# A change to a kernel

A Trainium2 kernel in Tile. Each change is traced through the code before it is run; then its result is given, and at the end why.

## The inputs

From the reference program:

~~~python
D_MODEL = 1024
BATCH = 1
SEQ = 512
DEPTH = 2
N_MIXERS = 2
N_GLA = (DEPTH + 1) // 2
N_NSA = DEPTH // 2
NORM_EPS = 1e-6
ROPE_THETA = 10000.0
NEG = -1e30
BIG = 1e9
GLA_HEADS = 4
GLA_DK = D_MODEL // 2 // GLA_HEADS
GLA_DV = D_MODEL // GLA_HEADS
GLA_QK = GLA_HEADS * GLA_DK
GLA_V = GLA_HEADS * GLA_DV
GLA_GATE_RANK = 16
GLA_GATE_NORMALIZER = 16.0
GLA_CHUNK = 64
GLA_IN = 2 * GLA_QK + GLA_V + GLA_GATE_RANK + GLA_V
NSA_HEADS = 16
NSA_GROUPS = 4
NSA_HPG = NSA_HEADS // NSA_GROUPS
NSA_DH = D_MODEL // NSA_HEADS
NSA_Q = NSA_HEADS * NSA_DH
NSA_KV = NSA_GROUPS * NSA_DH
CMP_BLOCK = 32
CMP_STRIDE = 16
CMP_HIDDEN = 256
SEL_BLOCK = 64
SEL_TOP = 16
WINDOW = 512
Q_BLOCK = 64
NSA_IN = NSA_Q + 6 * NSA_KV + 3 * NSA_HEADS + NSA_Q
DEPTH_2 = 1
N_HEADS = 16
HEAD_DIM = D_MODEL // N_HEADS
D_ATTN = N_HEADS * HEAD_DIM
BLOCK_Q = 128
SB_SCALE = HEAD_DIM ** -0.5
POOL_WINDOWS = (2, 4, 8, 16)
N_POOL_GROUPS = len(POOL_WINDOWS)
D_POOL = D_MODEL
IN_COLS = sum(SPLITS)
def setup_inputs(seed=0):
    out = dict(first_inputs(seed))
    for name, value in second_inputs(seed + 1).items():
        if name != "x":
            out[name + "_2"] = value
    return out
def setup_inputs(seed=0):
    import zlib
    import numpy as np
    out = dict(_drawn_inputs(seed))
    spreads = {}
    factors = {'gla_b_gk': 7.328,
     'nsa_b_gate': 8.0,
     'nsa_pe_k': 8.0,
     'nsa_pe_v': 2.81,
     'norm_gain_2': 8.0,
     'b_ada_2': 8.0,
     'pool_scale_2': 8.0}
    for name, (base, spread) in spreads.items():
        noise = np.random.default_rng([zlib.crc32(name.encode()), seed]).standard_normal(out[name].shape)
        drawn = base * np.exp(spread * noise) if base else spread * noise
        out[name] = __import__('jax').numpy.asarray(drawn.astype(out[name].dtype))
    for name, factor in factors.items():
        out[name] = (out[name] * factor).astype(out[name].dtype)
    return out
~~~

## The kernel

This version passes the check below. Parts that the changes do not touch are left out, as marked.

~~~python
import math
from contextlib import ExitStack
import numpy as np
import concourse.bass as bass
import concourse.tile as tile
from concourse import mybir
from concourse.masks import make_identity
from concourse._compat import with_exitstack
F32 = mybir.dt.float32
F32R = mybir.dt.float32r
BF16 = mybir.dt.bfloat16
I32 = mybir.dt.int32
AF = mybir.ActivationFunctionType
ALU = mybir.AluOpType
AX = mybir.AxisListType
P = 128
T = 512
D = 1024
KC = D // P
NB = T // P
EPS = 1e-6
NEG = -1e30
WINDOWS = (2, 4, 8, 16)
def nsa_steps(q_at, z_at):
    seq = [("q", 0), ("p", 0), ("cmp", 0)]
    for n in range(16):
        if n < 15:
            seq.append(("p", n + 1))
        seq.append(("pv", n))
        for g in range(4):
            if g < 3 and n == 4 * g + q_at:
                seq.append(("q", g + 1))
            if n == 4 * g + 3 and g < 3:
                seq.append(("cmp", g + 1))
            if n == min(4 * g + z_at, 15):
                seq.append(("z", g))
    return seq
SB_SLOTS = (
    ((0, 0), (("q", 1, 0), ("q", 1, 1))),
    ((0, 1), (("k", 1, 0), ("k", 1, 1))),
    ((1, 0), (("za", 0, 0), ("za", 0, 1), ("q", 2, 0))),
    ((1, 1), (("q", 2, 1), ("k", 2, 0), ("k", 2, 1))),
    ((2, 0), (("v", 2, 0), ("v", 2, 1), ("q", 3, 0))),
    ((2, 1), (("q", 3, 1), ("k", 3, 0), ("k", 3, 1))),
    ((3, 0), (("v", 3, 0), ("v", 3, 1), ("za", 1, 0))),
    ((3, 1), (("za", 1, 1), ("za", 2, 0), ("za", 2, 1))),
    (None, (("za", 3, 0), ("za", 3, 1))),
    (None, (("u", 0, 0), ("u", 0, 1))),
)
Z_FIRST = ((0, 0), (0, 1), (2, 1), (3, 0), (3, 1))
BANKS = {"pj": 2, "sc": 3, "tr": 2, "pv": 1}
BND = ((0, 2), (1, 3))
NSA_STEPS = nsa_steps(2, 7)
VEC = {}
_n = 0
for _name, _w in (("pre0", 8), ("post0", 8), ("pre1", 8), ("post1", 8), ("gain2", 8), ("pscale", 8),
# ... lines 57 to 59 left out
NVEC = _n
@with_exitstack
def tile_kernel(ctx, tc, xT, pos, vecs, w_gla, w_glr, w_gk, w_gla_out, w_nsa, w_tok, w_nsa_out, b_gate,
                pe_k, pe_v, ck1, cv1, ck2, cv2, cvec, w_ada, w_in2, pool_w, w_ba, w_bb, w_o2, out, dbg=None):
    nc = tc.nc
    V, S, G, TE = nc.vector, nc.scalar, nc.gpsimd, nc.tensor
    cp = ctx.enter_context(tc.tile_pool(name="consts", bufs=1))
    wp = ctx.enter_context(tc.tile_pool(name="weights", bufs=2))
    dp = ctx.enter_context(tc.tile_pool(name="dram", bufs=1, space=bass.MemoryType.DRAM))
    ps = ctx.enter_context(tc.tile_pool(name="psum", bufs=2, space=bass.MemoryType.PSUM))
    def f32(ap):
        return ap.bitcast(F32)
    def f32r(ap):
        return ap.bitcast(F32R)
    def dump(name, ap):
        if dbg is not None and name in dbg:
            nc.sync.dma_start(dbg[name], ap)
    S.preload_act_table_set("natural_log_exp_and_others")
    x = cp.tile([P, KC, T], F32, name="x")
    vec = cp.tile([P, NVEC], F32, name="vec")
    nc.sync.dma_start(vec, vecs)
    def load_x(c, t0):
        nc.sync.dma_start(x[:, c:c + 2, t0:t0 + 256], xT[:, c:c + 2, t0:t0 + 256])
    def vc(name, i=0):
        o = VEC[name][0] + i
        return vec[:, o:o + 1]
    ones = cp.tile([P, P], F32, name="ones")
    V.memset(ones, 1.0)
    ident = cp.tile([P, P], F32, name="ident")
    make_identity(nc, ident)
    ident_b = cp.tile([P, P], BF16, name="ident_b")
    V.tensor_copy(ident_b, ident)
    neg = cp.tile([P, P], BF16, name="neg")
    negs = cp.tile([P, P], BF16, name="negs")
# ... lines 94 to 97 left out
    hH = cp.tile([P, KC, T], F32R, name="hH")
    hL = cp.tile([P, KC, T], F32R, name="hL")
    mod = cp.tile([P, 24], F32, name="mod")
    norms = ctx.enter_context(ExitStack())
    npl = norms.enter_context(tc.tile_pool(name="norms", bufs=1, side="right"))
    def open_norms():
        nonlocal npl
        npl = norms.enter_context(tc.tile_pool(name="norms", bufs=1, side="right"))
    def load_unit(src, u, n=256, pool=None):
        hi = (pool or wp).tile([P, KC, n], F32R, tag="wh", name="w_hi")
        lo = (pool or wp).tile([P, KC, n], F32R, tag="wl", name="w_lo")
        h = n // 2
        for j in range(2):
            raw = wp.tile([P, KC, h], F32, tag="wr", name="w_raw", bufs=2)
            nc.sync.dma_start(raw, src[2 * u + j])
            s = slice(j * h, j * h + h)
            S.copy(hi[:, :, s], raw)
            V.tensor_sub(lo[:, :, s], raw, f32(hi[:, :, s]))
        return hi, lo
    ORDER = [(w_gla, u) for u in (8, 0, 2, 5, 6, 1, 3, 9, 10)]
    ORDER += [(w_gla_out, 0), (w_gla_out, 1), None, (w_tok, 0), (w_tok, 1)]
    ORDER += [(w_nsa, u) for u in (4, 7, 5, 6)]
    ORDER += [(w_nsa, st_[1] + (8 if st_[0] == "z" else 0)) for st_ in NSA_STEPS if st_[0] in ("q", "z")]
    ORDER += [(w_nsa_out, 0), (w_nsa_out, 1), None]
    ORDER += [(w_in2, 8), (w_in2, 9), None]
    base = {"q": 0, "k": 4, "v": 8, "za": 12, "u": 16}
    ORDER += [(w_in2, base[kd_] + g_) for _, prs_ in SB_SLOTS for kd_, g_, j_ in prs_ if j_ == 0]
    ORDER += [(w_in2, u) for u in (17, 20, 18, 21, 19, 22, 23)]
# ... lines 126 to 130 left out
    def prefetch(depth=1):
        while len(ahead) < depth and ORDER and ORDER[0]:
            o_ = ORDER.pop(0)
            ahead.append((o_, load_unit(*o_, n=280 if o_[0] is w_tok else 256)))
    def unit(src, u):
        prefetch()
        o_, t_ = ahead.pop(0)
        assert o_[0] is src and o_[1] == u
        prefetch()
        return t_
    def go_on():
        ORDER.pop(0)
        prefetch()
    def psum(tag):
        return ps.tile([P, 512], F32, tag=tag, name="ps_" + tag, bufs=BANKS[tag])
    def proj_feat(unit, j, p, aH, aL, m=P, t0=0, tn=T):
        wh, wl = unit
        s = slice(j * P, j * P + m)
        ts = slice(t0, t0 + tn)
        for k in range(KC):
            TE.matmul(p[:m, :tn], wh[:, k, s], aH[:, k, ts], start=(k == 0), stop=False)
            TE.matmul(p[:m, :tn], wh[:, k, s], aL[:, k, ts], start=False, stop=False)
            TE.matmul(p[:m, :tn], wl[:, k, s], aH[:, k, ts], start=False, stop=(k == KC - 1))
    def feat_pieces(unit, j, p, aH, aL):
        wh, wl = unit
        s = slice(j * P, j * P + P)
        for k in range(KC):
            TE.matmul(p, wh[:, k, s], aH[:, k], start=(k == 0), stop=False)
            TE.matmul(p, wh[:, k, s], aL[:, k], start=False, stop=False)
            TE.matmul(p, wl[:, k, s], aH[:, k], start=False, stop=(k == KC - 1))
            if k % 2:
                yield
    def tok_pieces(unit, tb, p, n, aH, aL):
        wh, wl = unit
        s = slice(tb * P, tb * P + P)
        for k in range(KC):
            TE.matmul(p[:, :n], aH[:, k, s], wh[:, k, :n], start=(k == 0), stop=False)
            TE.matmul(p[:, :n], aH[:, k, s], wl[:, k, :n], start=False, stop=False)
            TE.matmul(p[:, :n], aL[:, k, s], wh[:, k, :n], start=False, stop=(k == KC - 1))
            if k % 4 == 3:
                yield
    def proj_feats(jobs, aH, aL, t0, tn):
        ts = slice(t0, t0 + tn)
        for k in range(KC):
            for (wh, wl), j, p in jobs:
                s = slice(j * P, j * P + P)
                TE.matmul(p[:, :tn], wh[:, k, s], aH[:, k, ts], start=(k == 0), stop=False)
                TE.matmul(p[:, :tn], wh[:, k, s], aL[:, k, ts], start=False, stop=False)
                TE.matmul(p[:, :tn], wl[:, k, s], aH[:, k, ts], start=False, stop=(k == KC - 1))
    def proj_toks(jobs, aH, aL):
        for k in range(KC):
            for (wh, wl), tb, p, n in jobs:
                s = slice(tb * P, tb * P + P)
                TE.matmul(p[:, :n], aH[:, k, s], wh[:, k, :n], start=(k == 0), stop=False)
                TE.matmul(p[:, :n], aH[:, k, s], wl[:, k, :n], start=False, stop=False)
                TE.matmul(p[:, :n], aL[:, k, s], wh[:, k, :n], start=False, stop=(k == KC - 1))
    HALVES = (0, 256)
    def rsqrt(v, n):
        y = npl.tile([P, 4], F32, tag="rsy", name="rsy", bufs=2)[:, :n]
        t = npl.tile([P, 4], F32, tag="rst", name="rst", bufs=2)[:, :n]
        h = npl.tile([P, 4], F32, tag="rsh", name="rsh", bufs=2)[:, :n]
        V.tensor_scalar(t.bitcast(I32), v.bitcast(I32), 1, None, op0=ALU.logical_shift_right)
        V.tensor_scalar(y.bitcast(I32), t.bitcast(I32), -1, 0x5F3759DF, op0=ALU.mult, op1=ALU.add)
        V.tensor_scalar(h, v, -0.5, None, op0=ALU.mult)
        for _ in range(3):
            V.tensor_mul(t, y, y)
            V.tensor_mul(t, t, h)
            V.scalar_tensor_tensor(y, t, 1.5, y, op0=ALU.add, op1=ALU.mult)
        return y
    class Squares:
        def __init__(self, tag, pool_adds=()):
            self.tag = tag
            self.pool_adds = pool_adds
            self.acc = npl.tile([P, 256], F32, tag="acc" + tag, name="acc", bufs=2)
        def add(self, c, src, **kw):
            if c == 0:
                S.activation(self.acc, src, AF.Square, **kw)
                return
            q = npl.tile([P, 256], F32, tag="sq" + self.tag, name="sq", bufs=2)
            S.activation(q, src, AF.Square, **kw)
            (G if c in self.pool_adds else V).tensor_add(self.acc, self.acc, q)
        def rstd(self):
            p = psum("tr")
            for b in range(2):
                TE.matmul(p[:, b:b + 1], self.acc[:, b * P:(b + 1) * P], ones[:, 0:1], start=True, stop=True)
            v = npl.tile([P, 2], F32, tag="rsv", name="rsv", bufs=2)
            V.tensor_scalar(v, p[:, 0:2], 1.0 / D, EPS, op0=ALU.mult, op1=ALU.add)
            return rsqrt(v, 2)
    def spread(y):
        r = psum("tr")
        for b in range(2):
            d = npl.tile([P, P], F32, tag="rsd", name="rsd", bufs=2)
            V.tensor_scalar(d, ident, y[:, b:b + 1], None, op0=ALU.mult)
            TE.matmul(r[:, b * P:(b + 1) * P], ones, d, start=True, stop=True)
        return r[:, :256]
    def split_h(c, ts, tmp):
        S.copy(hH[:, c, ts], tmp)
        V.tensor_sub(hL[:, c, ts], tmp, f32(hH[:, c, ts]))
    def scaled_split(c, ts, gain):
        S.activation(hH[:, c, ts], x[:, c, ts], AF.Copy, scale=gain)
        V.scalar_tensor_tensor(hL[:, c, ts], x[:, c, ts], gain, f32(hH[:, c, ts]), op0=ALU.mult, op1=ALU.subtract)
    rc = cp.tile([P, NB], F32, name="rc")
    rT = cp.tile([P, T], F32, name="rT")
    def row_scales(t0, sq):
        y = sq.rstd()
        V.tensor_copy(rc[:, t0 // P:t0 // P + 2], y)
        S.copy(rT[:, t0:t0 + 256], spread(y))
    def reload(pool, src, c, ts):
        r = pool.tile([P, 2, 256], F32, tag="xr", name="xr", bufs=2)
        nc.sync.dma_start(r, src[:, c:c + 2, ts])
        return r
    def boundary(wsrc, gain, xsrc, gain2, mods=None, keep=None):
        for t0 in HALVES:
            for c in range(KC):
                split_h(c, slice(t0, t0 + 256), x[:, c, t0:t0 + 256])
        with tc.tile_pool(name="wout", bufs=2) as pool:
            us = [unit(wsrc, u) for u in range(2)] + [load_unit(wsrc, u, pool=pool) for u in (2, 3)]
            go_on()
            def out(t0, sq, m0):
                ts = slice(t0, t0 + 256)
                jobs = [(us[m // 2], m % 2, psum("sc") if m0 % 4 else psum("pj")) for m in range(m0, m0 + 2)]
                proj_feats(jobs, hH, hL, t0, 256)
                for m in range(m0, m0 + 2):
                    p = jobs[m - m0][2]
                    sq.add(m, p[:, :256])
                    S.activation(x[:, m, ts], p[:, :256], AF.Copy, scale=vc(gain, m))
            def post(t0, sq):
                ts = slice(t0, t0 + 256)
                r = spread(sq.rstd())
                sq = Squares("x")
                for c in range(KC):
                    if c % 2 == 0:
                        xo = reload(pool, xsrc, c, ts)
                    tmp = npl.tile([P, 256], F32, tag="ntmp", name="ptmp", bufs=2)
                    V.tensor_mul(tmp, x[:, c, ts], r)
                    (G if c % 2 else V).tensor_add(x[:, c, ts], xo[:, c % 2], tmp)
                    if mods is None:
                        scaled_split(c, ts, vc(gain2, c))
                    sq.add(c, x[:, c, ts])
                if keep is not None:
                    nc.sync.dma_start(keep[:, :, ts], x[:, :, ts])
                return sq
            def pre(t0, sq):
                if mods is None:
                    row_scales(t0, sq)
                    return
                ts = slice(t0, t0 + 256)
                r = spread(sq.rstd())
                for c in range(KC):
                    tmp = npl.tile([P, 256], F32, tag="ntmp", name="ntmp", bufs=2)
                    V.tensor_mul(tmp, x[:, c, ts], r)
                    S.activation(tmp, tmp, AF.Identity, scale=mods[0][:, c:c + 1], bias=mods[1][:, c:c + 1])
                    split_h(c, ts, tmp)
# ... lines 284 to 287 left out
            for i in range(4):
                if i == BND[mods is None][0]:
                    sqx = post(0, sqo)
                if i == BND[mods is None][1]:
                    pre(0, sqx)
                out(256, sqo2, 2 * i)
            sqx = post(256, sqo2)
        if mods is None:
            return lambda: pre(256, sqx)
        pre(256, sqx)
    OFF = [0, 128, 384, 768]
    BOTH = (((0,), (1,)), ((0,), (1,)), ((0, 1),), ((0, 1),))
    def turned(pool, ws, kb, es):
        n = T - kb * P
        pt = psum("tr")
        for j, e in enumerate(es):
            for qb in range(kb, NB):
                o = j * n + (qb - kb) * P
                TE.transpose(pt[:, o:o + P], ws[e][:, OFF[qb] + kb * P:OFF[qb] + (kb + 1) * P], ident)
        m = len(es) * n
        ph = pool.tile([P, T], F32R, tag="PTh", name="PTh", bufs=2)
        pl = pool.tile([P, T], F32R, tag="PTl", name="PTl", bufs=2)
        S.copy(ph[:, :m], pt[:, :m])
        V.tensor_sub(pl[:, :m], pt[:, :m], f32(ph[:, :m]))
        return [(e, (ph[:, j * n:(j + 1) * n], pl[:, j * n:(j + 1) * n])) for j, e in enumerate(es)]
    trig = ExitStack()
    tpl = trig.enter_context(tc.tile_pool(name="trig", bufs=1))
    cosT = tpl.tile([P, T], F32, name="cosT")
    sinT = tpl.tile([P, T], F32, name="sinT")
    def rope_tables(after):
        with tc.tile_pool(name="rope", bufs=1) as rp:
            pi_ = rp.tile([P, T], I32, name="pos_i")
            nc.sync.dma_start(pi_, pos.partition_broadcast(P))
            ang = rp.tile([P, T], F32, name="ang")
# ... lines 322 to 324 left out
            MAGIC = 12582912.0
# ... lines 326 to 329 left out
            LIM = 3.1415925
            for dst, quarter in ((sinT, 0.0), (cosT, 0.25)):
                kk = rp.tile([P, T], F32, tag="kk", name="kk")
# ... lines 333 to 335 left out
                rr = rp.tile([P, T], F32, tag="rr", name="rr")
# ... lines 337 to 345 left out
    amul = cp.tile([P, 8], F32, name="amul")
    def ada_steps(ap_, after):
        cb = ap_.tile([P, D], F32, name="cb")
# ... lines 349 to 351 left out
        for j in range(24):
            wt = ap_.tile([P, D], F32, tag="wada", name="wada", bufs=2)
# ... lines 354 to 365 left out
    with tc.tile_pool(name="gla", bufs=1) as gp:
        w_hi = wp.tile([P, KC, 272], F32R, tag="wh", name="w_hi")
        w_lo = wp.tile([P, KC, 272], F32R, tag="wl", name="w_lo")
        raws = [wp.tile([P, KC, 136], F32, tag="wr", name="w_raw", bufs=2) for _ in range(2)]
# ... lines 370 to 384 left out
        wgk = gp.tile([16, 512], F32, name="wgk")
        nc.sync.dma_start(wgk, w_gk)
        keep = gp.tile([P, 8, 64], F32, name="keep")
        G.memset(keep, 1.0)
        G.memset(keep[:, :, 0:1], 0.0)
        glrT = gp.tile([16, T], F32, name="glrT")
        GV = [gp.tile([P, NB, 256], F32, tag="gv", name="gv", bufs=2) for h in range(2)]
# ... lines 392 to 395 left out
        uz0 = load_unit(w_gla, 7, pool=early.enter_context(tc.tile_pool(name="gla_first", bufs=1)))
        prefetch()
        def gla_v(h, uv, gv, tbs, then=lambda: None):
# ... lines 399 to 402 left out
            for _, tb, pv, _ in jobs:
                V.tensor_scalar(gv[:, tb], pv[:, :256], rc[:, tb:tb + 1], None, op0=ALU.mult)
                if h == 0:
                    gl = gp.tile([P, 16], F32, tag="gl", name="gl", bufs=2)
# ... lines 407 to 420 left out
        AT = [gp.tile([P, P], F32, name="aT%d" % i) for i in range(2)]
        for t_ in AT:
            G.memset(t_[64:128, 0:64], 0.0)
        B = {}
        def gla_decay(h):
            pu = psum("sc")
            TE.matmul(pu, wgk[:, h * P:(h + 1) * P], glrT, start=True, stop=True)
            e1 = gp.tile([P, T], F32, tag="e1", name="e1", bufs=2)
# ... lines 429 to 431 left out
            ls = gp.tile([P, T], F32, tag="ls", name="ls", bufs=2)
            V.tensor_scalar(ls, pu, vc("bgk", h), 0.0, op0=ALU.add, op1=ALU.min)
            V.tensor_sub(ls, ls, e1)
            b = gp.tile([P, 8, 64], F32, tag="b", name="b", bufs=4)
# ... lines 436 to 439 left out
        ON = {}
        def gla_q(h, uq):
            b = B[h]
            ex = gp.tile([P, T], F32, tag="ex", name="ex", bufs=2)
# ... lines 444 to 447 left out
            qe = gp.tile([P, NB, 3, 64], F32, tag="qe", name="qe", bufs=2)
# ... lines 449 to 453 left out
            dec = gp.tile([P, NB, 2], F32, tag="dec", name="dec", bufs=2)
            S.activation(dec.rearrange("p a b -> p (a b)"), b[:, :, 63], AF.Exp, scale=1.0 / 16)
            V.tensor_mul(qe[:, :, 2], qe[:, :, 0], dec[:, :, 0:1].to_broadcast([P, NB, 64]))
            db = gp.tile([P, NB], F32, tag="db", name="db", bufs=2)
            V.tensor_mul(db, dec[:, :, 0], dec[:, :, 1])
            return qe, dec, db
        def gla_k(h, uk, dec):
            b = B[h]
            ex2 = gp.tile([P, T], F32, tag="ex", name="ex2", bufs=2)
            S.activation(ex2, b.rearrange("p c i -> p (c i)"), AF.Exp, scale=-1.0 / 16)
            G.tensor_mul(ex2, ex2, rT)
            ex3 = gp.tile([P, 8, 64], F32, tag="ex3", name="ex3", bufs=2)
# ... lines 466 to 471 left out
            kk = gp.tile([P, NB, 3, 64], F32, tag="kk", name="kk", bufs=2)
            kb = gp.tile([P, NB, 2, 64], F32, tag="kb", name="kb", bufs=2)
# ... lines 474 to 479 left out
        def gla_z(h, uz=None):
            uz = uz or unit(w_gla, 7 + h)
            for j in range(2):
                pz = psum("pj")
                proj_feat(uz, j, pz, hH, hL)
                V.tensor_mul(gz[:, 2 * h + j], pz, rT)
        def gla_core(h, gv):
            qe, dec, db = HQ[h]
            kk, kb = HK[h]
            St = gp.tile([P, 256], F32, tag="St", name="St", bufs=2)
            on = gp.tile([P, NB, 256], F32, tag="on", name="on", bufs=4)
            ss = gp.tile([P, NB], F32, tag="ss", name="ss", bufs=2)
            for a in range(NB):
# ... lines 493 to 505 left out
                scr = gp.tile([P, 256], F32, tag="scr", name="scr", bufs=2)
                S.activation(scr, po[:, :256], AF.Square, accum_out=ss[:, a:a + 1])
                V.tensor_copy(on[:, a], po[:, :256])
                if a < NB - 1:
                    pt = psum("tr")
                    TE.transpose(pt[:, :P], kb[:, a].rearrange("p b i -> p (b i)"), ident)
                    kt = gp.tile([P, P], F32, tag="kt", name="kt", bufs=2)
# ... lines 513 to 515 left out
                    Sn = gp.tile([P, 256], F32, tag="St", name="St", bufs=2)
# ... lines 517 to 526 left out
        def gla_gate(h):
            on = ON[h]
            zz = gz[:, 2 * h:2 * h + 2].rearrange("p a t -> p (a t)")
            S.activation(zz, zz, AF.Silu)
            for j in range(2):
                pt = psum("tr")
                for a in range(NB):
                    TE.transpose(pt[:, a * P:(a + 1) * P], on[:, a, j * P:(j + 1) * P], ident)
                c = 2 * h + j
                V.scalar_tensor_tensor(gz[:, c], pt, vc("hnorm", j), gz[:, c], op0=ALU.mult, op1=ALU.mult)
# ... lines 537 to 543 left out
        steps = ada_steps(adas.enter_context(tc.tile_pool(name="ada", bufs=1)), gz[:, 3, T - 1:T])
        def ada(n):
            for _ in range(n):
                next(steps, None)
        HQ, HK = {}, {}
        for g in range(2):
# ... lines 550 to 562 left out
            if g == 0:
                for h in (0, 1):
                    gla_gate(h)
                for h in (2, 3):
                    gv = gp.tile([P, NB, 256], F32, tag="gv", name="gv", bufs=2)
# ... lines 568 to 580 left out
    x1d = dp.tile([P, KC, T], F32, name="x1d")
    rest = boundary(w_gla_out, "post0", xT, "pre1", keep=x1d)
    dump("x1", x[:])
    with tc.tile_pool(name="nsa", bufs=1) as gp:
        bg = gp.tile([P, 48], F32, name="bg")
        nc.sync.dma_start(bg, b_gate.partition_broadcast(P))
        cmask = gp.tile([P, NB, 32], F32, name="cmask")
# ... lines 588 to 590 left out
        rv = gp.tile([P, 1], F32, name="rv")
        G.memset(rv, 1.0)
        G.affine_select(rv, rv, pattern=[[0, 1]], compare_op=ALU.is_ge, fill=0.0, base=-31, channel_multiplier=1)
        K2 = gp.tile([P, 4, 2, T], F32R, name="K2")
        kcm = gp.tile([P, 2, 4, P], F32, name="kcm")
        G.memset(kcm, 0.0)
        vv = gp.tile([P, NB, 2, 4, 2, 64], F32R, name="vv")
        vcm = gp.tile([P, 4, 4, 2, 64], F32R, name="vcm")
        G.memset(f32(vcm[:]), 0.0)
        gates = gp.tile([P, NB, 48], F32, name="gates")
# ... lines 601 to 622 left out
        def rope(p1, p2):
            r1 = gp.tile([P, T], F32, tag="r1", name="r1")
            r2 = gp.tile([P, T], F32, tag="r2", name="r2")
            tm = gp.tile([P, T], F32, tag="rtm", name="rtm", bufs=2)
            V.tensor_mul(r1, p1, cosT)
            tm2 = gp.tile([P, T], F32, tag="rtm", name="rtm2", bufs=2)
            V.tensor_mul(tm2, p1, sinT)
            V.tensor_mul(tm, p2, sinT)
            V.tensor_mul(r2, p2, cosT)
            V.tensor_sub(r1, r1, tm)
            V.tensor_add(r2, r2, tm2)
            return r1, r2
        def stack(r1, r2, i):
            t_ = gp.tile([64, T], F32, tag="stk", name="stk", bufs=2)
            for n, r in enumerate((r1, r2)):
                nc.sync.dma_start(t_[32 * n:32 * n + 32], r[32 * i:32 * i + 32])
            return t_
        def rope_unit(i):
            u = unit(w_nsa, i)
            p1 = psum("pj")
            proj_feat(u, 0, p1, hH, hL)
            p2 = psum("pj")
            proj_feat(u, 1, p2, hH, hL)
            return rope(p1, p2)
        with tc.tile_pool(name="cmp", bufs=1) as xp:
            def load_w1(src, m):
                t_ = xp.tile([P, 16, P], F32, tag="cw1", name="cw1", bufs=2)
                nc.sync.dma_start(t_, src[m])
                return t_
            w1k = [load_w1(ck1, m) for m in range(2)]
            STK = []
            for which, ped in enumerate((pe_k, pe_v)):
                st = xp.tile([P, 4, T], F32, tag="cst", name="cst", bufs=1)
# ... lines 656 to 667 left out
                pe = xp.tile([P, 16], F32, tag="pe", name="pe", bufs=2)
                nc.sync.dma_start(pe, ped)
                stp = xp.tile([P, 16, 4, 31], F32, tag="csp", name="csp", bufs=2)
# ... lines 671 to 675 left out
            def compress(which, w1s, w2d):
                stp = STK[which]
                hid = xp.tile([P, 2, 4, 32], F32, tag="hid", name="hid", bufs=2)
# ... lines 679 to 686 left out
                w2 = xp.tile([P, 2, 256 if which == 0 else 64], F32, tag="cw2%d" % which, name="cw2")
# ... lines 688 to 717 left out
        with tc.tile_pool(name="nsa_at", bufs=1) as tp:
            QS = {}
            QL = [tp.tile([P, T], F32R, name="Q2s%d" % i) for i in range(4)]
            for t_ in QL:
                G.memset(f32(t_[64:128]), 0.0)
            def nsa_q(g):
                r1, r2 = rope_unit(g)
                Q = []
# ... lines 726 to 728 left out
                sc = tp.tile([P, T], F32, tag="cmp", name="csc", bufs=3)
                S.copy(sc, pc)
                for i in range(4):
                    t_ = stack(r1, r2, i)
                    q = tp.tile([P, T], F32R, tag="Q2", name="Q2", bufs=4)
# ... lines 734 to 739 left out
            def nsa_cmp(g):
# ... lines 741 to 744 left out
                Pc = tp.tile([P, NB, 4, 32], F32, tag="cmp", name="Pc", bufs=3)
# ... lines 746 to 749 left out
                st1 = tp.tile([P, 16], F32, tag="st1", name="st1")
# ... lines 751 to 753 left out
                st2 = tp.tile([P, NB, 4], F32, tag="st2", name="st2")
# ... lines 755 to 764 left out
                PcH = tp.tile([P, T], F32R, tag="cmp", name="PcH", bufs=3)
                S.copy(PcH, pt2)
                PcL = tp.tile([P, T], F32R, tag="cmp", name="PcL", bufs=3)
                V.tensor_sub(PcL, pt2, f32(PcH[:]))
                return PcH, PcL
            def nsa_p(g, i):
                h = 4 * g + i
                q, qs = QS[g][0][i]
                pbs = [tp.tile([P, 1280], F32, tag="PB", name="PB", bufs=4) for _ in range(2)]
                sm = tp.tile([P, NB, 2], F32, tag="sm", name="sm", bufs=4)
                nmx = tp.tile([P, NB, 2], F32, tag="nmx", name="nmx", bufs=4)
                for qb in range(NB):
                    n = P * (qb + 1)
                    s = slice(qb * P, (qb + 1) * P)
                    if qb < 2:
                        p = psum("sc")
                        pp = p[:, :2 * n].rearrange("p (b n) -> p b n", b=2)
                        TE.matmul(pp, q[:, s], K2[:, g, :, 0:n], start=True, stop=False)
                        TE.matmul(pp, qs[:, s], K2[:, g, :, 0:n], start=False, stop=False)
                        TE.matmul(pp[:, :, n - P:n], ident_b, neg[:, None, :].to_broadcast([P, 2, P]),
                                  start=False, stop=True)
                        parts = [(pp[:, b], b) for b in range(2)]
                        V.tensor_reduce(nmx[:, qb], pp, axis=AX.X, op=ALU.max, negate=True)
                    else:
                        parts = []
                        for b in range(2):
                            p = psum("sc")
                            TE.matmul(p[:, :n], q[:, s], K2[:, g, b, 0:n], start=True, stop=False)
                            TE.matmul(p[:, :n], qs[:, s], K2[:, g, b, 0:n], start=False, stop=False)
                            TE.matmul(p[:, n - P:n], ident_b, neg, start=False, stop=True)
                            V.tensor_reduce(nmx[:, qb, b:b + 1], p[:, :n], axis=AX.X, op=ALU.max, negate=True)
                            parts.append((p[:, :n], b))
                    for pp_, b in parts:
                        S.activation(pbs[b][:, OFF[qb]:OFF[qb] + n], pp_, AF.Exp, bias=nmx[:, qb, b:b + 1],
# ... lines 799 to 801 left out
                for qb in range(NB):
                    for b in range(2):
                        o = slice(OFF[qb], OFF[qb] + P * (qb + 1))
                        G.tensor_scalar(pbs[b][:, o], pbs[b][:, o], sm[:, qb, b:b + 1], 0.0, op0=ALU.mult,
                                        op1=ALU.add)
                return pbs
            def nsa_pv(g, i, pbs, PcT):
                pv = psum("pv")
                for kb in range(NB):
                    for es in BOTH[kb]:
                        for b, pair in turned(tp, pbs, kb, es):
                            for p_ in pair:
                                first, last = (kb, b) == (0, 0) and p_ is pair[0], (kb, b) == (NB - 1, 1)
                                TE.matmul(pv[:, kb * P:], vv[:, kb, b, g].rearrange("p e d -> p (e d)"), p_,
                                          start=first, stop=last and p_ is pair[1])
                    if kb == 0:
                        for p_ in PcT:
                            TE.matmul(pv, vcm[:, g, i].rearrange("p e d -> p (e d)"), p_, start=False, stop=False)
                c = 2 * g + i // 2
                o = 64 * (i % 2)
                S.copy(x[o:o + 64, c], pv[64:128, :])
                V.tensor_add(x[o:o + 64, c], x[o:o + 64, c], pv[0:64, :])
            def nsa_z(g):
                u = unit(w_nsa, 8 + g)
                for j in range(2):
                    c = 2 * g + j
                    p = psum("pj")
                    proj_feat(u, j, p, hH, hL)
                    zz = tp.tile([P, T], F32, tag="cmp", name="zz", bufs=3)
                    V.tensor_mul(zz, p, rT)
                    S.activation(zz, zz, AF.Silu)
                    V.tensor_mul(x[:, c], x[:, c], zz)
            PB, PC = {}, {}
            for kind, n in NSA_STEPS:
# ... lines 836 to 841 left out
                elif kind == "p":
                    PB[n] = nsa_p(n // 4, n % 4)
                else:
                    nsa_pv(n // 4, n % 4, PB[n], PC[n // 4])
        dump("nsa_og", x[:])
    trig.close()
    open_norms()
    x2d = dp.tile([P, KC, T], F32, name="x2d")
# ... lines 850 to 852 left out
    with tc.tile_pool(name="sb_qk", bufs=1) as qp, tc.tile_pool(name="sb_v", bufs=2) as vp, ExitStack() as later:
        gp = None
        zero = vp.tile([P, 1], F32, name="zero", bufs=1)
        G.memset(zero, 0.0)
        TQ, TK, SV = {}, {}, {}
        QL = [qp.tile([P, T], F32R, name="SQs%d" % i) for i in range(6)]
        for t_ in QL:
            G.memset(f32(t_[64:128]), 0.0)
        def sb_split_v(g, tb, p):
            if g not in SV:
                SV[g] = vp.tile([P, NB, 4, 2, 64], F32R, tag="SV", name="SV", bufs=2)
            p = p[:, :256].rearrange("p (i d) -> p i d", i=4)
            S.copy(SV[g][:, tb, :, 0], p)
            V.tensor_sub(SV[g][:, tb, :, 1], p, f32(SV[g][:, tb, :, 0]))
        def sb_vs(uvs, t0):
            tbs = (t0 // P, t0 // P + 1)
            jobs = [(uvs[g], tb, psum("sc") if g else psum("pj"), 256) for g in range(2) for tb in tbs]
            for js in (jobs,) if t0 else (jobs[:2], jobs[2:]):
                proj_toks(js, hH, hL)
            for i, (_, tb, p, _) in enumerate(jobs):
                sb_split_v(i // 2, tb, p)
        def sb_q(g, j, p, t0=0, tn=T):
            ts = slice(t0, t0 + tn)
            for e in range(2):
                pe_ = p[64 * e:64 * e + 64, :tn]
                if t0 == 0:
                    TQ[g, 2 * j + e] = (qp.tile([P, T], F32R, tag="SQ", name="SQ", bufs=6),
                                        QL[(4 * g + 2 * j + e) % 6])
                q, qs = TQ[g, 2 * j + e]
                S.activation(q[0:64, ts], pe_, AF.Copy, scale=0.125)
                V.scalar_tensor_tensor(qs[0:64, ts], pe_, 0.125, f32(q[0:64, ts]), op0=ALU.mult, op1=ALU.subtract)
                S.copy(q[64:128, ts], f32(q[0:64, ts]))
        def sb_k(g, j, p, t0=0, tn=T):
            ts = slice(t0, t0 + tn)
            for e in range(2):
                pe_ = p[64 * e:64 * e + 64, :tn]
                if t0 == 0:
                    TK[g, 2 * j + e] = qp.tile([P, T], F32R, tag="SK", name="SK", bufs=6)
                k_ = TK[g, 2 * j + e]
                S.copy(k_[0:64, ts], pe_)
                V.tensor_sub(k_[64:128, ts], pe_, f32(k_[0:64, ts]))
        done = set()
        def sb_za(g, j, p):
            c = 2 * g + j
            zt = gp.tile([P, T], F32, tag="zt", name="zt", bufs=2)
            S.activation(zt, p, AF.Sigmoid)
            assert ((g, j) in done) == ((g, j) not in Z_FIRST)
            if (g, j) in done:
                V.tensor_mul(zt, p, zt)
                V.tensor_mul(x[:, c], x[:, c], zt)
            else:
                V.tensor_mul(x[:, c], p, zt)
            done.add((g, j, "z"))
        UNIT, UP = {}, []
        def sb_proj(kind, g, j):
            if j == 0:
                UNIT[kind] = unit(w_in2, base[kind] + g)
            if kind == "v":
                for tb in (2 * j, 2 * j + 1):
                    p = psum("pj")
                    yield from tok_pieces(UNIT[kind], tb, p, 256, hH, hL)
                    sb_split_v(g, tb, p)
                return
            p = psum("pj")
            for n_, _ in enumerate(feat_pieces(UNIT[kind], j, p, hH, hL)):
                if n_ < 3:
                    yield
            if kind == "u":
                UP.append(p)
            else:
                {"q": sb_q, "k": sb_k, "za": sb_za}[kind](g, j, p)
            yield
        W = {}
        def sb_w(g, pr):
            w = gp.tile([P, 2, 1280], F32, tag="SW", name="SW", bufs=2)
            W[g, pr] = w
            for qb in range(NB):
                n = P * (qb + 1)
                s = slice(qb * P, (qb + 1) * P)
                for es in ((0, 1),) if qb < 2 else ((0,), (1,)):
                    m = len(es)
                    p = psum("sc")[:, :m * n].rearrange("p (e n) -> p e n", e=m)
                    for j, e in enumerate(es):
                        (q, qs), k_ = TQ[g, 2 * pr + e], TK[g, 2 * pr + e]
                        TE.matmul(p[:, j], q[:, s], k_[:, 0:n], start=True, stop=False)
                        TE.matmul(p[:, j], qs[:, s], k_[:, 0:n], start=False, stop=False)
                        TE.matmul(p[:, j, n - P:n], ident_b, negs, start=False, stop=True)
                    sg = gp.tile([P, T], F32, tag="sg", name="sg",
                                 bufs=3)[:, :m * n].rearrange("p (e n) -> p e n", e=m)
                    be = gp.tile([P, T], F32, tag="be", name="be",
                                 bufs=2)[:, :m * n].rearrange("p (e n) -> p e n", e=m)
                    S.activation(be, p, AF.Sigmoid, scale=-1.0)
                    S.activation(sg, p, AF.Sigmoid)
                    sf = SF.pop(0)
                    SF.append(sf)
                    for j in range(m):
                        V.tensor_tensor_scan(sf[:, j, T - n:T][:, ::-1], be[:, j][:, ::-1],
                                             zero[:, 0:1].to_broadcast([P, n]), 1.0, ALU.mult, ALU.add)
                    G.tensor_mul(w[:, es[0]:es[-1] + 1, OFF[qb]:OFF[qb] + n], sg, sf[:, 0:m, T - n + 1:T + 1])
                    yield
        def sb_pv():
            last = None
            for g in range(4):
                for pr in range(2):
                    c = 2 * g + pr
                    dst = gp.tile([P, T], F32, tag="zt", name="ov", bufs=2) if (g, pr) in Z_FIRST else x[:, c]
                    for e in range(2):
                        pv = psum("pv")
                        for kb in range(NB):
                            with tc.high_priority(400):
                                (_, pair), = turned(gp, [W[g, pr][:, e_] for e_ in range(2)], kb, (e,))
                            yield
                            if last:
                                last()
                            yield
                            def last(g=g, pr=pr, c=c, dst=dst, e=e, kb=kb, pv=pv, pair=pair):
                                for p_ in pair:
                                    TE.matmul(pv[:, kb * P:], SV[g][:, kb, 2 * pr + e].rearrange("p e d -> p (e d)"),
                                              p_, start=(kb == 0 and p_ is pair[0]),
                                              stop=(kb == NB - 1 and p_ is pair[1]))
                                if kb < NB - 1:
                                    return
                                s = slice(64 * e, 64 * e + 64)
                                S.copy(dst[s], pv[64:128, :])
                                V.tensor_add(dst[s], dst[s], pv[0:64, :])
                                if e:
                                    done.add((g, pr))
                                    if (g, pr) in Z_FIRST:
                                        assert (g, pr, "z") in done
                                        G.tensor_mul(x[:, c], dst, x[:, c])
            yield
            last()
        uvs = [unit(w_in2, 8 + g) for g in range(2)]
        with tc.tile_pool(name="sb_first", bufs=2) as fp:
            uq, uk = load_unit(w_in2, 0, pool=fp), load_unit(w_in2, 4, pool=fp)
            go_on()
            for t0 in HALVES:
                sb_vs(uvs, t0)
                for u, to in ((uq, sb_q), (uk, sb_k)):
                    for j in range(2):
                        p = psum("pj")
                        proj_feat(u, j, p, hH, hL, t0=t0, tn=256)
                        to(0, j, p, t0, 256)
        gp = later.enter_context(tc.tile_pool(name="sb", bufs=1))
        SF = [gp.tile([P, 2, T + 1], F32, name="SF%d" % i) for i in range(2)]
        for sf in SF:
            G.memset(sf[:, :, T:T + 1], 1.0)
        pvs = sb_pv()
        with tc.manual_schedule(engines={mybir.EngineType.PE}):
            for n, (pair, prs) in enumerate(SB_SLOTS):
                scores = sb_w(*pair) if pair else iter(())
                projs = (None for pr_ in prs for _ in sb_proj(*pr_))
                if n == 2:
                    next(pvs)
                for i in range(8):
                    if n > 1 and (n, i) != (2, 0):
                        next(pvs, None)
                    next(scores, None)
                    for _ in range(4 * len(prs) * (i + 1) // 8 - 4 * len(prs) * i // 8):
                        next(projs)
                    if n > 1:
                        next(pvs, None)
                for _ in projs:
                    pass
            for _ in pvs:
                pass
        dump("sb_og", x[:])
    with tc.tile_pool(name="br", bufs=1) as gp:
        pH = gp.tile([P, KC, T], F32R, name="pH")
        pL = gp.tile([P, KC, T], F32R, name="pL")
        aH = gp.tile([P, KC, T], F32R, name="aH")
        aL = gp.tile([P, KC, T], F32R, name="aL")
        icnt = gp.tile([P, 16], F32, name="icnt")
        G.iota(icnt, pattern=[[1, 16]], base=1, channel_multiplier=0, allow_small_or_imprecise_dtypes=True)
        V.reciprocal(icnt, icnt)
        DD, PW = {}, {}
        def pool_diff(g, ready=None):
            win = WINDOWS[g]
            uu = None if ready else unit(w_in2, 16 + g)
            pw = gp.tile([P, 2, 256], F32, tag="zt", name="pw", bufs=4)
            nc.sync.dma_start(pw, pool_w[:, g])
            dH = gp.tile([P, 2, T], F32R, tag="dH", name="dH", bufs=2)
            dL = gp.tile([P, 2, T], F32R, tag="dL", name="dL", bufs=2)
            for j in range(2):
                p = ready[j] if ready else psum("pj")
                if not ready:
                    proj_feat(uu, j, p, hH, hL)
                u0 = gp.tile([P, T], F32, tag="zt", name="u0", bufs=4)
# ... lines 1041 to 1043 left out
                while sh < win:
                    nx = gp.tile([P, T], F32, tag="us", name="us", bufs=3)
# ... lines 1046 to 1049 left out
                d = gp.tile([P, T], F32, tag="us", name="ud", bufs=3)
# ... lines 1051 to 1053 left out
                V.tensor_sub(d[:, :win], d[:, :win], u0[:, :win])
                S.copy(dH[:, j], d)
                V.tensor_sub(dL[:, j], d, f32(dH[:, j]))
            pwh = gp.tile([P, 2, 256], F32R, tag="pwh", name="pwh")
            pwl = gp.tile([P, 2, 256], F32R, tag="pwl", name="pwl")
            S.copy(pwh, pw)
            V.tensor_sub(pwl, pw, f32(pwh[:]))
            DD[g] = dH, dL, pwh, pwl
        def pool_out(g):
            dH, dL, pwh, pwl = DD[g]
            uz = unit(w_in2, 20 + g)
            for j in range(2):
# ... lines 1066 to 1068 left out
                zt = gp.tile([P, T], F32, tag="zt", name="zt", bufs=4)
                S.activation(zt, p, AF.Sigmoid)
                V.tensor_mul(zt, p, zt)
                pm = psum("sc")
                js = slice(j * P, (j + 1) * P)
                for k in range(2):
                    TE.matmul(pm, pwh[:, k, js], dH[:, k], start=(k == 0), stop=False)
                    TE.matmul(pm, pwh[:, k, js], dL[:, k], start=False, stop=False)
                    TE.matmul(pm, pwl[:, k, js], dH[:, k], start=False, stop=(k == 1))
                V.scalar_tensor_tensor(zt, pm, vc("pscale", c), zt, op0=ALU.mult, op1=ALU.mult)
                S.copy(pH[:, c], zt)
                V.tensor_sub(pL[:, c], zt, f32(pH[:, c]))
        for g in range(4):
            pool_diff(g, None if g else UP)
            if g:
                pool_out(g - 1)
        pool_out(3)
        for c in range(KC):
            S.copy(aH[:, c], x[:, c])
            V.tensor_sub(aL[:, c], x[:, c], f32(aH[:, c]))
        def merge(src_m, src_w, oH, oL, add):
            for i in range(4):
                um = unit(w_in2, src_m + i)
                sgs = []
                for j in range(2):
                    p = psum("pj")
                    proj_feat(um, j, p, hH, hL)
                    sg = gp.tile([P, T], F32, tag="zt", name="sgm", bufs=4)
                    S.activation(sg, p, AF.Sigmoid)
                    sgs.append(sg)
                uw = unit(src_w, i)
                for j in range(2):
# ... lines 1101 to 1103 left out
                    if add:
                        V.tensor_mul(sg, p2, sg)
                        V.tensor_add(x[:, m], x[:, m], sg)
                    else:
                        V.tensor_mul(x[:, m], p2, sg)
        merge(28, w_bb, pH, pL, False)
        merge(24, w_ba, aH, aL, True)
    for t0 in HALVES:
        for c in range(KC):
            split_h(c, slice(t0, t0 + 256), x[:, c, t0:t0 + 256])
    open_norms()
    with tc.tile_pool(name="wout", bufs=2) as pool:
        us = [unit(w_o2, u) for u in range(2)] + [load_unit(w_o2, u, pool=pool) for u in (2, 3)]
        for t0 in HALVES:
            ts = slice(t0, t0 + 256)
            sq = Squares("o")
            for m in range(KC):
# ... lines 1121 to 1132 left out
def _units(w, n=P):
    w = np.asarray(w)
    k, m = w.shape
    return np.ascontiguousarray(w.reshape(k // P, P, m // n, n).transpose(2, 1, 0, 3))
def _fm(v):
    return np.asarray(v).reshape(-1, P).T
def layout(inp):
    f = {k: np.asarray(v) for k, v in inp.items()}
    a = {}
    a["xT"] = np.ascontiguousarray(f["x"][0].T.reshape(KC, P, T).transpose(1, 0, 2))
    a["pos"] = np.ascontiguousarray(f["positions"][0].astype(np.int32, copy=False))
    inv = np.float32(10000.0) ** (-np.arange(0, 64, 2, dtype=np.float32) / np.float32(64))
    parts = {"pre0": f["pre_norm"][0], "post0": f["post_norm"][0], "pre1": f["pre_norm"][1],
             "post1": f["post_norm"][1], "gain2": f["norm_gain_2"][0], "pscale": f["pool_scale_2"][0],
             "fgain": f["final_gain_2"], "bada": f["b_ada_2"][0], "bgk": f["gla_b_gk"][0],
             "hnorm": f["gla_head_norm"][0], "inv": np.tile(inv, 4)}
# ... lines 1149 to 1155 left out
    def rot(cols):
        c = cols.reshape(D, 4, 2, 32).transpose(0, 2, 1, 3)
        return c.reshape(D, 256)
# ... lines 1159 to 1182 left out
ARGS = ["xT", "pos", "vecs", "w_gla", "w_glr", "w_gk", "w_gla_out", "w_nsa", "w_tok", "w_nsa_out", "b_gate",
        "pe_k", "pe_v", "ck1", "cv1", "ck2", "cv2", "cvec", "w_ada", "w_in2", "pool_w", "w_ba", "w_bb", "w_o2"]
def kernel(**inputs):
# ... lines 1186 to 1190 left out
    for name in ARGS:
        arrays[f"in_{name}_dram"] = a[name]
        args.append(nc.dram_tensor(f"in_{name}_dram", a[name].shape, mybir.dt.from_np(a[name].dtype),
                                   kind="ExternalInput").ap())
    args.append(nc.dram_tensor("out_0_dram", (P, KC, T), F32, kind="ExternalOutput").ap())
    with tile.TileContext(nc) as tc:
        tile_kernel(tc, *args)
    r = run_bass_kernel_spmd(nc, [arrays], core_ids=[0])
# ... lines 1199 to 1201 left out
~~~

## The check

Each version is built for the chip and then run in the instruction-level simulator with its race detector on. The run must end, and the outputs must be finite and agree with the reference within bounds. A version can fail by a data race, a semaphore race, a deadlock, NaN or inf, wrong values, a read of memory that it has not written, or a refusal by the build. The simulator fills memory that was never written with NaN and refuses most reads of bytes that still belong to an earlier tile. Tile gives a tile its slot at its first write; tiles of one tag take their slots in the order in which the code first writes them, while other ready work may be reordered; a deadlock over slots is found when the kernel is built.

## Change 1, to the kernel above

~~~diff
--- before.py
+++ after.py
@@ -37,17 +37,16 @@
     return seq
 SB_SLOTS = (
     ((0, 0), (("q", 1, 0), ("q", 1, 1))),
-    ((0, 1), (("k", 1, 0), ("k", 1, 1))),
-    ((1, 0), (("za", 0, 0), ("za", 0, 1), ("q", 2, 0))),
-    ((1, 1), (("q", 2, 1), ("k", 2, 0), ("k", 2, 1))),
-    ((2, 0), (("v", 2, 0), ("v", 2, 1), ("q", 3, 0))),
-    ((2, 1), (("q", 3, 1), ("k", 3, 0), ("k", 3, 1))),
-    ((3, 0), (("v", 3, 0), ("v", 3, 1), ("za", 1, 0))),
-    ((3, 1), (("za", 1, 1), ("za", 2, 0), ("za", 2, 1))),
-    (None, (("za", 3, 0), ("za", 3, 1))),
-    (None, (("u", 0, 0), ("u", 0, 1))),
+    ((0, 1), (("k", 1, 0), ("k", 1, 1), ("za", 0, 0))),
+    ((1, 0), (("za", 0, 1), ("q", 2, 0), ("q", 2, 1))),
+    ((1, 1), (("k", 2, 0), ("k", 2, 1), ("v", 2, 0))),
+    ((2, 0), (("v", 2, 1), ("q", 3, 0), ("q", 3, 1))),
+    ((2, 1), (("k", 3, 0), ("k", 3, 1), ("v", 3, 0))),
+    ((3, 0), (("v", 3, 1), ("za", 1, 0), ("za", 1, 1))),
+    ((3, 1), (("za", 2, 0), ("za", 2, 1), ("za", 3, 0))),
+    (None, (("za", 3, 1), ("u", 0, 0), ("u", 0, 1))),
 )
-Z_FIRST = ((0, 0), (0, 1), (2, 1), (3, 0), (3, 1))
+Z_FIRST = ((0, 0), (0, 1), (3, 0), (3, 1))
 BANKS = {"pj": 2, "sc": 3, "tr": 2, "pv": 1}
 BND = ((0, 2), (1, 3))
 NSA_STEPS = nsa_steps(2, 7)
@@ -103,6 +102,8 @@
     def open_norms():
         nonlocal npl
         npl = norms.enter_context(tc.tile_pool(name="norms", bufs=1, side="right"))
+    splits = None
+    step = 0
     def load_unit(src, u, n=256, pool=None):
         hi = (pool or wp).tile([P, KC, n], F32R, tag="wh", name="w_hi")
         lo = (pool or wp).tile([P, KC, n], F32R, tag="wl", name="w_lo")
@@ -110,10 +111,19 @@
         for j in range(2):
             raw = wp.tile([P, KC, h], F32, tag="wr", name="w_raw", bufs=2)
             nc.sync.dma_start(raw, src[2 * u + j])
-            s = slice(j * h, j * h + h)
-            S.copy(hi[:, :, s], raw)
-            V.tensor_sub(lo[:, :, s], raw, f32(hi[:, :, s]))
+            def split(s=slice(j * h, j * h + h), raw=raw):
+                S.copy(hi[:, :, s], raw)
+                V.tensor_sub(lo[:, :, s], raw, f32(hi[:, :, s]))
+            if splits is None:
+                split()
+            else:
+                splits.append((step + 2 + j, split))
         return hi, lo
+    def run_splits(all_=False):
+        while splits and (all_ or splits[0][0] <= step):
+            splits.pop(0)[1]()
+            if not all_:
+                return
     ORDER = [(w_gla, u) for u in (8, 0, 2, 5, 6, 1, 3, 9, 10)]
     ORDER += [(w_gla_out, 0), (w_gla_out, 1), None, (w_tok, 0), (w_tok, 1)]
     ORDER += [(w_nsa, u) for u in (4, 7, 5, 6)]
@@ -134,6 +144,7 @@
             ahead.append((o_, load_unit(*o_, n=280 if o_[0] is w_tok else 256)))
     def unit(src, u):
         prefetch()
+        run_splits(True)
         o_, t_ = ahead.pop(0)
         assert o_[0] is src and o_[1] == u
         prefetch()
@@ -951,21 +962,24 @@
                     G.tensor_mul(w[:, es[0]:es[-1] + 1, OFF[qb]:OFF[qb] + n], sg, sf[:, 0:m, T - n + 1:T + 1])
                     yield
         def sb_pv():
-            last = None
+            last, PV = None, {}
             for g in range(4):
                 for pr in range(2):
                     c = 2 * g + pr
-                    dst = gp.tile([P, T], F32, tag="zt", name="ov", bufs=2) if (g, pr) in Z_FIRST else x[:, c]
                     for e in range(2):
-                        pv = psum("pv")
                         for kb in range(NB):
-                            with tc.high_priority(400):
-                                (_, pair), = turned(gp, [W[g, pr][:, e_] for e_ in range(2)], kb, (e,))
+                            (_, pair), = turned(gp, [W[g, pr][:, e_] for e_ in range(2)], kb, (e,))
                             yield
                             if last:
                                 last()
                             yield
-                            def last(g=g, pr=pr, c=c, dst=dst, e=e, kb=kb, pv=pv, pair=pair):
+                            def last(g=g, pr=pr, c=c, e=e, kb=kb, pair=pair):
+                                if kb == 0:
+                                    PV["pv"] = psum("pv")
+                                    if e == 0:
+                                        PV["to"] = gp.tile([P, T], F32, tag="zt", name="ov",
+                                                           bufs=2) if (g, pr) in Z_FIRST else x[:, c]
+                                pv, dst = PV["pv"], PV["to"]
                                 for p_ in pair:
                                     TE.matmul(pv[:, kb * P:], SV[g][:, kb, 2 * pr + e].rearrange("p e d -> p (e d)"),
                                               p_, start=(kb == 0 and p_ is pair[0]),
@@ -998,24 +1012,30 @@
         for sf in SF:
             G.memset(sf[:, :, T:T + 1], 1.0)
         pvs = sb_pv()
-        with tc.manual_schedule(engines={mybir.EngineType.PE}):
+        E = mybir.EngineType
+        splits = []
+        with tc.manual_schedule(engines={E.PE, E.DVE, E.Activation, E.Pool}):
             for n, (pair, prs) in enumerate(SB_SLOTS):
                 scores = sb_w(*pair) if pair else iter(())
                 projs = (None for pr_ in prs for _ in sb_proj(*pr_))
-                if n == 2:
+                if n == 1:
                     next(pvs)
                 for i in range(8):
-                    if n > 1 and (n, i) != (2, 0):
+                    step += 1
+                    run_splits()
+                    if n and (n, i) != (1, 0):
                         next(pvs, None)
                     next(scores, None)
                     for _ in range(4 * len(prs) * (i + 1) // 8 - 4 * len(prs) * i // 8):
                         next(projs)
-                    if n > 1:
+                    if n:
                         next(pvs, None)
                 for _ in projs:
                     pass
             for _ in pvs:
                 pass
+            run_splits(True)
+        splits = None
         dump("sb_og", x[:])
     with tc.tile_pool(name="br", bufs=1) as gp:
         pH = gp.tile([P, KC, T], F32R, name="pH")
~~~

### Trace

1. Hunks in order.
   - `SB_SLOTS` goes from ten entries to nine and `Z_FIRST` loses `(2, 1)`; this moves use of tags SQ, SK, SV, zt and pj.
   - New `splits = None` and `step = 0` in the kernel scope.
   - `load_unit` wraps its copy and subtract in `split`, run at once or queued (tags wh, wl, wr); `run_splits` drains the queue.
   - `unit` calls `run_splits(True)`.
   - `sb_pv` asks for the pv bank and the `ov` tile inside `last`, and drops `high_priority`.
   - The manual schedule covers PE, DVE, Activation and Pool, `pvs` starts at n == 1, and the queue is drained at the end.

2. Weight order. `ORDER` takes entries with `j_ == 0`: q1, k1, za0, q2, k2, v2, q3, k3, v3, za1, za2, za3, u0, then 17, 20 and so on. `sb_proj` calls `unit` at j == 0 in the same sequence, so `assert o_[0] is src and o_[1] == u` holds. Every j = 1 follows its own j = 0 before the next unit (v2: slots 3 and 4; za1: slot 6), so `UNIT[kind]` is the right pair each time.

3. Can a unit be multiplied before its split is emitted? `go_on()` loaded q1 while `splits` was None, so its split was emitted at once. In slot 0, `unit` pops q1 and prefetches k1 at step 1, queueing splits for steps 3 and 4. `unit(k1)` in slot 1 drains whatever remains through `run_splits(True)` before it pops. The default arguments bind `s` and `raw`; `hi` and `lo` belong to that call. The last prefetch, unit 17, is drained by `run_splits(True)` before `splits = None`. No matmul precedes its split.

4. Slots of wr, wh and wl with deferred splits. Before each new load the old splits have been emitted, so the two raw slots have their releases behind them. When za0's `hi` is first written, q1's matmuls (slot 0) are already emitted, which frees one of the two wh slots. Middle case: u0, loaded at `unit(za3)` in slot 7, replaces za2, whose j = 1 ended earlier in that slot. No split waits for later work on its own engine.

5. Generator counts. A projection of any kind yields 4 times: features after three inner yields plus one, v through two `tok_pieces` of two yields. Three projections give 12, matching `4 * len(prs)`; two give 8. With 12, the running totals after i = 0..7 are 1, 3, 4, 6, 7, 9, 10, 12. A first feature projection converts at i = 2, a second at i = 5, a third at i = 7. `sb_pv` needs 64 × 2 + 1 yields; slots 1 to 8 consume 1 + 127 = 128, and `for _ in pvs` finishes the last pair.

6. Is W complete before the transposes that now come one slot sooner? `sb_w` yields six times (1 + 1 + 2 + 2), so it finishes at i = 5 of slot n. Pair n is turned in slot n + 1, at i = 0..7. SW has 2 buffers: W of pair 2 is first written in slot 2 over pair 0, whose transposes were all emitted in slot 1. At slot 2, i = 0, the turn reads pair 1. The order closes it.

7. SQ with 6 buffers. In slot 0, q(1,1) converts at i = 7 onto the buffers of q(0,0), read by scores at i ≤ 5. In slot 2, q(2,0) converts at i = 5 onto heads 2 and 3 of group 0, read in slot 1; q(2,1) at i = 7 onto group 1 heads 0 and 1, read in slot 2 up to i = 5. In slot 4, q(3,1) at i = 7 does the same against group 2. `QL[(4 * g + 2 * j + e) % 6]` rotates identically, and each access precedes the overwrite, so Tile's dependency goes backward only.

8. SK with 6 buffers. k(1,0) fills the fifth and sixth at slot 1, i = 2, and slot 2 needs it. k(2,1) in slot 3 takes group 1 heads 0 and 1, read in slot 2. k(3,1) in slot 5 takes group 2 heads 0 and 1, read in slot 4. Nothing live is taken.

9. Does SV[2] deadlock against SV[0], now that DVE and Activation are also ordered? v(2,0) is the third projection of slot 3; its first `sb_split_v` runs at pull 11, i = 7. Pair 1's final `last`, the last reader of SV[0], is emitted at slot 3, i = 0. SV[3] in slot 5, i = 7, against pair 3's `last` at slot 5, i = 0, is the same. v(2,1) finishes in slot 4, before pair 4 reads SV[2] in slot 5.

10. The assertions on `done`. Pair p finishes at slot p + 2, i = 0.
    - za(0,0) runs in slot 1 and pair 0 finishes in slot 2: z first, as listed. za(0,1) runs in slot 2, i = 2, and pair 1 finishes in slot 3.
    - za(1,0) and za(1,1) run in slot 6, after slots 4 and 5.
    - za(2,0) runs in slot 7 after slot 6; za(2,1) in slot 7, i = 5, after pair 5 at slot 7, i = 0. Dropping `(2, 1)` is consistent.
    - za(3,0) runs in slot 7, i = 7, before slot 8, i = 0; za(3,1) in slot 8, i = 2, before the tail.

11. zt has two buffers. The `ov` tile takes its slot at its first write, e = 0 and kb = 3, so at i = 4 of its slot, and frees it at the `G.tensor_mul` of the next slot's i = 0. In slot 7, ov(3,0) takes one buffer at i = 4, za(2,1) the other at i = 5, then za(3,0) asks at i = 7. Would za(3,0) wait for ov(3,0), whose multiply needs za(3,0)? Slots are allocated from a free pool, and za(2,1)'s buffer is freed by the V multiply at i = 5. The cycle does not form. Two `ov` tiles never overlap: the first ends at i = 0, the next begins at i = 4.

12. The closure in `last`. `PV["pv"]` is set at kb == 0 of each e, and `PV["to"]` only at e == 0; the calls run strictly in order, so kb = 3 of one e reads its own bank before the next e replaces it. The pv bank is 1 deep, and its `S.copy` and `V.tensor_add` are emitted before the next `start`. For pair (2,1) `dst` is now `x[:, 5]`; both halves are written before za(2,1) reads it.

13. Four engines in fixed order. PTh and PTl hold two tiles: tile k − 1 is read at i, second pull, before tile k + 1 is written at i + 1. tr, sc, sg and be are consumed in the same emission. pj ends with the two `UP` tiles, after za(3,1) released its bank. Each wait found points to earlier-emitted work, so no cycle arises.

14. Added memory: none; no tag or buffer count grows. The hidden lines touch neither `SB_SLOTS` nor the new queue as far as the printed part shows.

15. Weighing. No fault was found. The riskiest access is SV[2] over SV[0] under fixed Activation order, closed by `last()` at slot 3, i = 0, ahead of the split at i = 7; next is the zt pair in slot 7, closed by free-pool allocation. Forecast: the version should build, run to its end and agree.

Verdict before the run: it passes the check (chance of passing: 86 in 100).

### Result

The version passed the check. It also gave the right result on a Trainium2 chip.

## Why change 1 passed

A near version deadlocked:

~~~text
DeadlockException: Deadlock detected!
Tile SW_7970 (needed by I-7984, InstTensorTensor from kernel.py::963) is waiting for a slot of tag 'SW' (without tag= or offset=, a tile's tag is its name) of pool 'sb' (bufs=2); all of that tag's slots are held by SW_7675, SW_7820.
Tile w_raw_8159 (needed by I-8160, InstDMACopy from kernel.py::114) is waiting for a slot of tag 'wr' of pool 'weights' (bufs=2); all of that tag's slots are held by w_raw_7989, w_raw_8157.
[cut]
~~~

From that version to this one:

~~~diff
--- before.py
+++ after.py
@@ -38,15 +38,14 @@
 SB_SLOTS = (
     ((0, 0), (("q", 1, 0), ("q", 1, 1))),
-    ((0, 1), (("k", 1, 0), ("k", 1, 1))),
-    ((1, 0), (("za", 0, 0), ("za", 0, 1), ("q", 2, 0))),
-    ((1, 1), (("q", 2, 1), ("k", 2, 0), ("k", 2, 1))),
-    ((2, 0), (("v", 2, 0), ("v", 2, 1), ("q", 3, 0))),
-    ((2, 1), (("q", 3, 1), ("k", 3, 0), ("k", 3, 1))),
-    ((3, 0), (("v", 3, 0), ("v", 3, 1), ("za", 1, 0))),
-    ((3, 1), (("za", 1, 1), ("za", 2, 0), ("za", 2, 1))),
-    (None, (("za", 3, 0), ("za", 3, 1))),
-    (None, (("u", 0, 0), ("u", 0, 1))),
+    ((0, 1), (("k", 1, 0), ("k", 1, 1), ("za", 0, 0))),
+    ((1, 0), (("za", 0, 1), ("q", 2, 0), ("q", 2, 1))),
+    ((1, 1), (("k", 2, 0), ("k", 2, 1), ("v", 2, 0))),
+    ((2, 0), (("v", 2, 1), ("q", 3, 0), ("q", 3, 1))),
+    ((2, 1), (("k", 3, 0), ("k", 3, 1), ("v", 3, 0))),
+    ((3, 0), (("v", 3, 1), ("za", 1, 0), ("za", 1, 1))),
+    ((3, 1), (("za", 2, 0), ("za", 2, 1), ("za", 3, 0))),
+    (None, (("za", 3, 1), ("u", 0, 0), ("u", 0, 1))),
 )
-Z_FIRST = ((0, 0), (0, 1), (2, 1), (3, 0), (3, 1))
+Z_FIRST = ((0, 0), (0, 1), (3, 0), (3, 1))
 BANKS = {"pj": 2, "sc": 3, "tr": 2, "pv": 1}
 BND = ((0, 2), (1, 3))
@@ -1020,15 +1019,15 @@
                 scores = sb_w(*pair) if pair else iter(())
                 projs = (None for pr_ in prs for _ in sb_proj(*pr_))
-                if n == 2:
+                if n == 1:
                     next(pvs)
                 for i in range(8):
                     step += 1
                     run_splits()
-                    if n > 1 and (n, i) != (2, 0):
+                    if n and (n, i) != (1, 0):
                         next(pvs, None)
                     next(scores, None)
                     for _ in range(4 * len(prs) * (i + 1) // 8 - 4 * len(prs) * i // 8):
                         next(projs)
-                    if n > 1:
+                    if n:
                         next(pvs, None)
                 for _ in projs:
~~~

The easiest place to break is tag SW, which has `bufs=2`. W of pair `(1, 0)` is first written by `G.tensor_mul(w[...], sg, ...)` in slot 2 at i = 0, and it needs the slot of pair `(0, 0)`. `if n == 1:` puts all eight `turned` calls of that pair in slot 1, so the slot's last readers stand earlier in the fixed order.

In the near version, which has `if n == 2:`, the first of those calls stands in slot 2 ahead of i = 0 and the other seven at i = 1 to 7. The multiply at i = 0 then waits for transposes emitted after it. The fifth `V.tensor_tensor_scan` of the pair, at i = 2, must wait for that multiply to read `SF`. Behind the scan, in fixed DVE order, stand the `V.tensor_sub` calls that release the transposes' banks. The message names `SW_7970` waiting, with `SW_7675` and `SW_7820` holding both slots. These are likely W of the third, first and second pairs; the `w_raw_8159` wait is likely a consequence.

The kernel before change 1 has the same `if n == 2:`, but only PE was fixed, so ready DVE and Activation work could pass the blocked scan. The rule comes from the code and the message: an engine in fixed order must not wait for a slot freed by work emitted later if that work in turn depends on what the wait holds back.

The trace in hindsight. The forecast was right. Step 6 decided it: pair 2 is written in slot 2 "over pair 0, whose transposes were all emitted in slot 1". The near version's message shows what happens when that fails. Recounting found one harmless slip, in step 3: unit 17 is loaded in slot 8 at i = 3, so its splits are emitted by `run_splits()` at i = 5 and i = 6, and the closing `run_splits(True)` finds the queue empty. The other counts hold: the yields are 64 × 2 + 1 = 129, of which slots 1 to 8 take 16 + 7 × 16 = 128, and the SQ, SK and SV rotations agree. Step 15 ranked SV first; the evidence points to the SW wait closed in step 6. The pass settles the doubts on zt in step 11, SV in step 9 and engine order in step 13. Step 14 relied in part on hidden lines.

To carry over. When a manual schedule is widened to more engines, check for each tag with few buffers that the last reader of the old tile is emitted before the first write of the new one, because reordering on the newly fixed engines may have been what hid the wait.
